# A change to a kernel

A Trainium2 kernel in Tile. Each change is traced through the code before it is run; then its result is given, and at the end why.

## The inputs

From the reference program:

~~~python
D_MODEL = 1024
BATCH = 1
SEQ = 128
DEPTH = 1
DEC_BATCH = 1
DEC_SEQ = 1024
PAST_LEN = 128
GRID_W = 64
MIX_WIDTH = D_MODEL
LRU_WIDTH = MIX_WIDTH // 2
LRU_BLOCKS = 8
LRU_BLOCK_W = LRU_WIDTH // LRU_BLOCKS
LRU_CONV_WIDTH = 4
LRU_CONV_PAD_LEFT = 2
LRU_C = 8.0
RET_WIDTH = MIX_WIDTH - LRU_WIDTH
RET_HEADS = 4
RET_HEAD_DIM = RET_WIDTH // RET_HEADS
RET_CHUNK = 128
IN_WIDTH = 2 * LRU_WIDTH + 4 * RET_WIDTH
FFN_HIDDEN = ((8 * D_MODEL // 3 + 127) // 128) * 128
FFN_CONV_WIDTH = 3
N_MOD = 6
EPS = 1e-6
kernel_name = 'hymba_rglru_retention_convffn_dit_step'
~~~

The reference program's inputs, by name, type and shape:

~~~text
x_prompt: float32 [1, 128, 1024]
x_sample: float32 [1, 1024, 1024]
state_lru_fw: float32 [1, 1, 512]
state_lru_bw: float32 [1, 1, 512]
state_ret_fw: float32 [1, 1, 4, 128, 128]
state_ret_bw: float32 [1, 1, 4, 128, 128]
c: float32 [1, 1024]
c_ctx: float32 [1024]
norm1_w: float32 [1, 1024]
w_mod: float32 [1, 1024, 6144]
b_mod: float32 [1, 6144]
w_in: float32 [1, 1024, 3072]
lru_conv_w: float32 [1, 4, 512]
lru_conv_b: float32 [1, 512]
lru_wa_fw: float32 [1, 8, 64, 64]
lru_ba_fw: float32 [1, 512]
lru_wx_fw: float32 [1, 8, 64, 64]
lru_bx_fw: float32 [1, 512]
lru_lambda_fw: float32 [1, 512]
lru_wa_bw: float32 [1, 8, 64, 64]
lru_ba_bw: float32 [1, 512]
lru_wx_bw: float32 [1, 8, 64, 64]
lru_bx_bw: float32 [1, 512]
lru_lambda_bw: float32 [1, 512]
ret_decay_fw: float32 [1, 4]
ret_decay_bw: float32 [1, 4]
ret_gn_w: float32 [1, 512]
w_out: float32 [1, 1024, 1024]
norm2_w: float32 [1, 1024]
ffn_w_gate: float32 [1, 1024, 2816]
ffn_w_up: float32 [1, 1024, 2816]
ffn_conv_w: float32 [1, 3, 3, 2816]
ffn_conv_b: float32 [1, 2816]
ffn_w_down: float32 [1, 2816, 1024]
final_norm_w: float32 [1024]
~~~

## The kernel

This version passes the check below. Parts that the changes do not touch are left out, as marked.

~~~python
import numpy as np
import concourse.bass as bass
import concourse.tile as tile
from concourse import mybir
F32 = mybir.dt.float32
F32R = mybir.dt.float32r
BF16 = mybir.dt.bfloat16
AF = mybir.ActivationFunctionType
ALU = mybir.AluOpType
MUL, ADD, SUB = ALU.mult, ALU.add, ALU.subtract
D = 1024
T = 1152
NB = 3
BW = 384
NT = 9
KD = 8
LW = 512
FH = 2816
NF = 22
EPS = 1e-6
U = T
HW = U + 16
P_N1, P_N2, P_CW, P_CB, P_GB, P_LAM, P_H0, P_GN = 0, 8, 16, 32, 36, 52, 385, 68
P_BM, P_FW, P_FB, P_NE, P_DL, P_C, P_BG = 72, 104, 302, 324, 352, 353, 369
NP = 393
SEQ = ('c1 m0 p0 x0 h0 m1 x1 h1 m2 x2 w1 c0 m3 x3 m4 x4 w2 m5 x5 l0 m6 x6 w3 p1 m7 x7 | '
       'y0 s0 t1 y1 s1 t2 l1 y2 s2 t3 y3 s3 t4 y4 s4 t5 y5 s5 t6 y6 s6 t7 y7 s7 t8 t0')
WARM, NU, CD = 4, 14, 1
PIN0 = True
PIN1 = False
PINH = True
PINS = False
G0 = 0
ND = (0, 6)
CPIN = ()
M0 = 9
FB = (6, 0, 1)
EXTRA = ((4, 'l', 0), (20, 'g', 0))
PA, PB = (), ()
PINL = True
PRE = (10, 300, 100)
PM = [(m, k) for m in (1, 2, 3) for k in range(0, 8, 2)]
TORD = (1, 2, 3, 0, 4, 5, 6, 7, 8)
ORDER = ("R0 L0 R0 L0 R0 L0 R0 R0 R1 L1 L0 R1 R0 L1 L1 R1 R1 R1 R1 L2 "
         "R2 L1 R2 L2 R2 R3 L2 R2 R2 R2 R3 L3 R3 R3 L3 R3 L3 R3 L2 L3")
FIRST = (0, 12, 16, 8)
class Rot:
    def __init__(self, views):
        self.v, self.i = views, -1
    def __call__(self):
        self.i += 1
        return self.v[self.i % len(self.v)]
def body(tc, I, O):
    nc = tc.nc
    V, S, G, PE, Q = nc.vector, nc.scalar, nc.gpsimd, nc.tensor, nc.sync
    from contextlib import ExitStack
    ctx = ExitStack()
    with ctx:
        cp_ = ctx.enter_context(tc.tile_pool(name="cst", bufs=1))
        wp = ctx.enter_context(tc.tile_pool(name="wp", bufs=1))
        hp = ctx.enter_context(tc.tile_pool(name="hp", bufs=16))
        pp = ctx.enter_context(tc.tile_pool(name="pp", bufs=1, space=bass.MemoryType.PSUM))
        dp = ctx.enter_context(tc.tile_pool(name="dp", bufs=1, space=bass.MemoryType.DRAM))
        ps = pp.tile([128, 8, 512], F32, name="ps")
        ysc = dp.tile([NT, KD, 128, 128], F32, name="ysc")
        x2sc = dp.tile([NT, 128, D], F32, name="x2sc")
        rvec = dp.tile([2, 4, 128], F32, name="rvec")
        tvec = dp.tile([4, 256], F32, name="tvec")
        mrow = dp.tile([2, 2, D], F32, name="mrow")
        def new(n):
            uid[0] += 1
            return cp_.tile([128, n], F32, name="c%d" % uid[0])
        uid = [0]
        ident, par = new(128), new(NP)
        Ac2, Bc2 = new(16), new(16)
        stat, mh = new(32), new(8)
        nlru, b1c, gcol = new(8), new(16), new(16)
        def wr():
            return wp.tile([128, 1024], F32, name="wr", tag="wr", bufs=4)
        def wh():
            return wp.tile([128, 1024], F32R, name="wh", tag="wh", bufs=3)
        def wl():
            return wp.tile([128, 1024], F32R, name="wl", tag="wl", bufs=3)
        def wg():
            return wp.tile([128, 1024], F32, name="wg", tag="g", bufs=2)
        def wt():
            return wp.tile([128, 1024], F32, name="wt", tag="wt", bufs=2)
        def ht_(n=U, dt=F32R, name="h", h0=0):
            return hp.tile([128, HW], dt, name=name, tag="h")[:, h0:h0 + n]
        pj = tc.tile_pool(name="pj", bufs=1)
        pq = pj.__enter__()
        def u_(name, n=U, dt=F32):
            return pq.tile([128, n], dt, name=name, tag="u", bufs=NU)
        def t_(name, n, bufs):
            return pq.tile([128, n], F32, name=name, tag=name, bufs=bufs)
        Ac1, Bc1, rcol, ecol, negsp, halfsp, mc = (
            t_(n, w, 1) for n, w in (("Ac1", 16), ("Bc1", 16), ("rcol", 28), ("ecol", 28), ("negsp", 8), ("halfsp", 8), ("mc", 64)))
        def pc(o, n=1):
            return par[:, o:o + n]
        hh = [ht_(U + 2, name="hh", h0=HW - U - 2) for _ in range(KD)]
        hl = [ht_(U + 2, name="hl", h0=HW - U - 2) for _ in range(KD)]
        def b3(v):
            return v.rearrange("p (b n) -> p b n", b=NB)
        def psg(b0):
            return ps[:, b0:b0 + NB, 0:BW]
        gb = Rot([0, 3])
        sbk = Rot([6, 7])
        def mm(out, l, r, start, stop):
            PE.matmul(out, l, r, start=start, stop=stop, skip_group_check=True)
        after, last_load = None, [None]
        def prep(src, n=1024, new=None):
            with tc.high_priority(offset=PREP):
                raw, h, l = (a()[:, :n] for a in new or (wr, wh, wl))
                with tc.issue_after(after) if after else ExitStack():
                    last_load[0] = Q.dma_start(raw, src)
                S.activation(h, raw, AF.Copy)
                G.tensor_tensor(l, raw, h.bitcast(F32), SUB)
            return h, l
        def cols(b, shift):
            return slice(b * BW, (b + 1) * BW) if not shift else slice(0 if b == 0 else 2 + b * BW, 2 + (b + 1) * BW)
        def gemm_T(b0, w, xh, xl, shift=False):
            h, l = (a.rearrange("p (k m) -> p k m", m=128) for a in w)
            nk = len(xh)
            for k in range(nk):
                for i, (a, x) in enumerate(((h, xh), (h, xl), (l, xh))):
                    for b in range(NB):
                        o = slice(2 if shift and b else 0, BW + 2 if shift else BW)
                        mm(ps[:, b0 + b, o], a[:, k, :], x[k][:, cols(b, shift)],
                           k == 0 and i == 0, k == nk - 1 and i == 2)
        def mj():
            return pq.tile([128, D], BF16, name="mj")
        def order():
            return tc.issue_after(after) if after else ExitStack()
        def crow_load(c):
            with order():
                ld = Q.dma_start(crow[c], I["crow"][:, c * D:(c + 1) * D].to_broadcast([128, D]))
            S.activation(crow[c], crow[c], AF.Silu)
            return ld
        xs, xb, msc, msh = {}, {}, {}, {}
        def x_load(k):
            xs[k] = u_("xs")[:, BW:]
            with order():
                return Q.dma_start(xs[k], I["xt"][k, :, BW:])
        def y_load(k):
            xb[k] = t_(*YT[k])
            with order():
                return Q.dma_start(xb[k], I["xt"][k, :, :BW])
        def mod_load(k):
            msc[k] = wg() if k % 2 else wr()
            with order():
                return Q.dma_start(msc[k], I["wm"][0, k])
        def shift_load(k):
            msh[k] = wr()
            with order():
                return Q.dma_start(msh[k], I["wms"][k])
        def tok_load(t):
            raw = wg()
            with order():
                ld = Q.dma_start(raw, I["x"][t * 128:(t + 1) * 128])
            S.activation(raw, raw, AF.Square, accum_out=stat[:, t:t + 1])
            return ld
        def par_load(i):
            with order():
                return Q.dma_start(ident, I["ident"]) if i else Q.dma_start(par, I["par"])
        YT = [(n, BW, c) for n, c in (("kb", 2), ("qf", 1), ("qb", 1), ("am", 1), ("kb", 2), ("qf", 1), ("qb", 1), ("am", 1))]
        crow = [wt() for c in range(2)]
# ... lines 167 to 170 left out
        for _ in range(WARM):
# ... lines 172 to 175 left out
        PREP = 0
        wf, wf0, wx = [], [], []
        def wf_load(p, v=slice(0, D)):
            if v.start == 0:
                wf0.append(u_("wraw")[:, :D])
            with order():
                return Q.dma_start(wf0[p][:, v], I["wfirst"][p, :, v])
        def half_load(i):
            return wf_load(0, slice(i * 512, (i + 1) * 512))
        def wf_prep(k):
            p, v = k // 2, slice(k % 2 * 512, (k % 2 + 1) * 512)
            if k % 2 == 0:
                wf.append((wh(), wl()) if p < 3 else (u_("wf", D, F32R), u_("wf", D, F32R)))
            h, l = (a[:, v] for a in wf[p])
            S.activation(h, wf0[p][:, v], AF.Copy)
            tc.keep_in_program_order(V.tensor_tensor(l, wf0[p][:, v], h.bitcast(F32), SUB))
        def wl_load(i):
            raw = wr()
            wx.append(raw)
            with order():
                return Q.dma_start(raw, I["win"][EXTRA[i][0]])
        def wx_prep(i):
            h, l = u_("wf", D, F32R), u_("wf", D, F32R)
            wf.append((h, l))
            S.activation(h, wx[i], AF.Copy)
            tc.keep_in_program_order(V.tensor_tensor(l, wx[i], h.bitcast(F32), SUB))
        def loads(seq):
            nonlocal after
            for a in seq.split():
                ld = {"w": wf_load, "m": mod_load, "s": shift_load, "x": x_load, "y": y_load, "c": crow_load,
                      "p": par_load, "l": wl_load, "h": half_load, "t": tok_load}[a[0]](int(a[1])) or last_load[0]
                after = ld.ins
# ... lines 208 to 233 left out
        def cond(v, k):
            return v.rearrange("p (c k) -> p c k", c=2)[:, :, k]
        def mod_dot(dst, k, raw, rows, junk, pin=False, cs=(1, 0), pool=()):
            for c in cs:
                if c in pool:
                    G.tensor_tensor(raw, raw, rows[c], MUL)
                    S.activation(raw, raw, AF.Copy, accum_out=dst[:, 8 * c + k:8 * c + k + 1])
                    continue
                i = V.scalar_tensor_tensor(junk if c == 1 else raw, raw, 1.0, rows[c], MUL, MUL,
                                           accum_out=dst[:, 8 * c + k:8 * c + k + 1])
                if pin and c == cs[0]:
                    tc.keep_in_program_order(i)
# ... lines 246 to 249 left out
        SS = u_("ss")
        def scale(k, c, pin=False):
            mod_dot(Ac1, k, msc[k], crow, mj(), pin, cs=(c,), pool=(0,) if k in PA else ())
            a = Ac1[:, 8 * c + k:8 * c + k + 1]
            S.activation(a, a, AF.Identity, bias=nb[:, k:k + 1], scale=pc(P_N1 + k))
        def shift(k):
            mod_dot(Bc1, k, msh[k], crow, mj(), pool=(0,) if k in PB else ())
            sh, bm = cond(Bc1, k), pc(P_BM + 8 + k)
            S.activation(hh[k][:, 0:2], sh, AF.Identity, bias=bm)
            V.scalar_tensor_tensor(hl[k][:, 0:2], sh, bm, hh[k][:, 0:2].bitcast(F32), ADD, SUB)
        def modulate(k, c, src, lo, hi, pin=False):
            sc = Ac1[:, 8 * c + k:8 * c + k + 1]
            h = hh[k][:, 2 + lo:2 + hi]
            S.activation(h, src, AF.Copy, scale=sc)
            i = V.scalar_tensor_tensor(hl[k][:, 2 + lo:2 + hi], src, sc, h.bitcast(F32), MUL, SUB)
            if pin:
                tc.keep_in_program_order(i)
        def norm(blks, b):
# ... lines 268 to 277 left out
            S.activation(r.rearrange("p (b n) -> p b n", b=n), ps[:, b:b + n, 0:BW], AF.Copy)
        def m_const(i, kind, c, src):
            d = mc[:, 2 * i:2 * i + 2]
            S.activation(d, src, AF.Copy, scale=128.0 ** -0.5 if kind == "k" else 1.0)
            if kind != "x":
                return [d]
            e = mc[:, 48 + 2 * c:50 + 2 * c]
            V.tensor_scalar(e, d, pc(P_CW + 8 + c), pc(P_CB + c), MUL, ADD)
            return [e, d]
        def m_func(kind, c):
            f = {"l": AF.Gelu_apprx_tanh, "g": AF.Silu}.get(kind, AF.Identity)
            sc = 128.0 ** -0.5 if kind == "k" else 1.0
            return ((f, pc(P_CW + 8 + c)), (f, 1.0)) if kind == "x" else ((f, sc),)
        def m_finish(kind, c, dst, cs, pin=False):
            for e, (d, (f, sc)) in enumerate(zip(dst, m_func(kind, c))):
                for n, v in enumerate((slice(0, 128), slice(128, T))):
                    i = S.activation(d[:, v], dst[-1][:, v], f, bias=cs[e][:, n:n + 1], scale=sc)
                    if pin:
                        tc.keep_in_program_order(i)
        def w_first(j, k):
            if j >= 4:
                return [v[:, k * 128:(k + 1) * 128] for v in wf[j]]
            return [v.rearrange("p (k j m) -> p k j m", k=2, j=4)[:, k % 2, j] for v in wf[k // 2]]
        def part(k, js, blks, bank, by_tile):
            prod = [(j, i, w, x) for j in js for i, (w, x) in enumerate(zip((0, 0, 1), (hh, hl, hh)))]
            prod = [p + (blk,) for p in (prod if by_tile else sorted(prod, key=lambda q: q[1])) for blk in blks]
            for j, i, w, x, blk in sorted(prod, key=lambda q: (q[1], q[4])) if k == 0 and len(blks) == 2 else prod:
                mm(ps[:, bank(j, blk), 2 if blk else 0:BW + 2], w_first(j, k)[w], x[k][:, cols(blk, True)],
                   k == 0 and i == 0, k == KD - 1 and i == 2)
        def sample(k):
            for lo, hi in ((BW, 2 * BW), (2 * BW, T)) if k == 0 else ((BW, T),):
                modulate(k, 1, xs[k][:, lo - BW:hi - BW], lo, hi, PINH)
        def block0(k):
            modulate(k, 0, xb[k][:, 0:128], 0, 128)
            modulate(k, 1, xb[k][:, 128:], 128, BW)
            shift(k)
# ... lines 314 to 331 left out
        FK = tuple(zip(FIRST, "xkvq", (0,) * 4)) + EXTRA
        def raw_out(i, b):
            S.activation(early[i][-1][:, BW:].rearrange("p (b n) -> p b n", b=2), ps[:, b:b + 2, 2:BW + 2], AF.Copy)
# ... lines 335 to 367 left out
        for _ in range(G0):
# ... lines 369 to 381 left out
        def mtile(i, kind, c):
# ... lines 383 to 393 left out
            return dst
        def mod_bg(m, k, dst, rows, junk, raw, pin=False):
            with tc.issue_after(after) if after and m < 4 else ExitStack():
                Q.dma_start(raw, I["wm"][m, k])
            mod_dot(dst, k, raw, rows, junk, pin, pool=(0,) if (m, k) in PM else ())
        def mod_gate(g, grow):
            for c in range(2):
                v = gcol[:, 8 * c:8 * c + 8]
                V.tensor_tensor(v, v, pc(P_BG + 8 * g, 8), ADD)
            b = sbk()
            PE.transpose(ps[0:16, b, 0:128], gcol, ident)
            S.activation(grow[0:16, 0:128], ps[0:16, b, 0:128], AF.Copy)
            Q.dma_start(mrow[g].rearrange("c (k n) -> (c k) n", n=128), grow[0:16, 0:128])
# ... lines 407 to 417 left out
        def lru(c):
# ... lines 419 to 429 left out
            gw = [a.rearrange("p (g m) -> p g m", m=128) for a in wgt]
            def gate(i, dst):
                g = gb()
                gemm_T(g, (gw[0][:, i, :], gw[1][:, i, :]), [xh], [xl])
                S.activation(b3(dst), psg(g), AF.Sigmoid, bias=pc(P_GB + 4 * i + c))
# ... lines 435 to 470 left out
        def ret(h):
            RK, = mtile(12 + h, "k", h)
            yield
            RV, = mtile(16 + h, "v", h)
            yield
            RVN, RSB, RSF = (u_(n) for n in ("rvn", "rsb", "rsf"))
# ... lines 477 to 485 left out
            SB, SF = (v[:, 0:1024].rearrange("p (c e) -> p c e", e=128) for v in (RSB, RSF))
# ... lines 487 to 526 left out
            RQ, = mtile(8 + h, "q", h)
            yield
            RG, = mtile(20 + h, "g", h)
            yield
            for blk in range(3):
# ... lines 532 to 542 left out
                for i in range(3):
                    t = 3 * blk + i
                    c = t - 1
                    o = ps[:, bo, i * 128:(i + 1) * 128]
                    mm(o, tl(am, i), tl(RVN, t), True, c < 0)
                    if c >= 0:
                        mm(o, tl(qb, i), SB[:, c], False, False)
                        mm(o, tl(qf, i), SF[:, c], False, True)
                on = t_("kb", BW, 2)
                bnst, bnag, gsc = t_("bnst", 18, 2), t_("bnag", 6, 2), t_("gsc", 8, 2)
# ... lines 553 to 557 left out
                var, rstd = gsc[:, 0:3], gsc[:, 3:6]
                V.tensor_scalar(var, ag[:, :, 1], EPS, None, ADD)
                G.tensor_tensor(rstd, var, mh[:, 0:3], ALU.pow)
                for i in range(3):
                    V.tensor_scalar(tl(on, i), ps[:, bo, i * 128:(i + 1) * 128], bnag[:, 2 * i:2 * i + 1],
                                    rstd[:, i:i + 1], SUB, MUL)
                b = sbk()
                for i in range(3):
                    PE.transpose(ps[:, b, i * 128:(i + 1) * 128], tl(on, i), ident)
                sl = slice(blk * BW, (blk + 1) * BW)
                V.scalar_tensor_tensor(RG[:, sl], ps[:, b, 0:BW], pc(P_GN + h), RG[:, sl], MUL, MUL)
                Q.dma_start(ysc[3 * blk:3 * blk + 3, 2 * h + 1].rearrange("t p i -> p t i"),
                            RG[:, sl].rearrange("p (t i) -> p t i", i=128))
            yield
        gens = {"LR"[i] + str(c): f(c) for c in range(4) for i, f in enumerate((lru, ret))}
        for i, g in enumerate(ORDER.split()):
            PREP = PRE[1] if i >= PRE[0] else PRE[2]
            next(gens[g])
            if i >= M0:
                mod_step()
        assert not todo
        Q.dma_start(O["nlru"], nlru)
        mod_gate(0, t_("so", 128, 1))
        g1 = [wg(), wg()]
        pj.__exit__(None, None, None)
        fp = ctx.enter_context(tc.tile_pool(name="fp", bufs=1))
        h2 = [fp.tile([128, KD, U], F32R, name="h2%d" % i) for i in range(2)]
        h2h, h2l = ([v[:, k, :] for k in range(KD)] for v in h2)
        woh = [ht_(D, name="woh") for _ in range(KD)]
        wol = [ht_(D, name="wol") for _ in range(KD)]
        Y = {}
        def y_load(t, part):
            if part == 0:
                Y[t] = (wh(), wl())
            y, (h, l) = wr(), Y[t]
            sl = slice(0, 768) if part == 0 else slice(768, 1024)
            ks = slice(0, 6) if part == 0 else slice(6, 8)
            Q.dma_start(y[:, sl].rearrange("p (k i) -> p k i", i=128), ysc[t, ks].rearrange("k p i -> p k i"))
            S.activation(h[:, sl], y[:, sl], AF.Copy)
            V.tensor_tensor(l[:, sl], y[:, sl], h[:, sl].bitcast(F32), SUB)
        def wo_prep(k):
            raw = wr()
            Q.dma_start(raw, I["wout"][k])
            S.activation(woh[k], raw, AF.Copy)
            G.tensor_tensor(wol[k], raw, woh[k].bitcast(F32), SUB)
        def nat(pair, xh, xl, w_h, w_l, first, last, hs=(0, 1)):
            for h in hs:
                for i, (a, w) in enumerate(((xh, w_h), (xh, w_l), (xl, w_h))):
                    mm(ps[:, pair + h, :], a, w[:, h * 512:(h + 1) * 512], first and i == 0, last and i == 2)
        def y_mm(t, k, pair):
            h, l = Y[t]
            sl = slice(k * 128, (k + 1) * 128)
            nat(pair, h[:, sl], l[:, sl], woh[k], wol[k], k == 0, k == KD - 1)
        def post(t, pair):
            xv = wr()
            Q.dma_start(xv, I["x"][t * 128:(t + 1) * 128])
            tm = wt()
            c = 0 if t == 0 else 1
            V.tensor_tensor(tm.rearrange("p (h n) -> p h n", h=2), ps[:, pair:pair + 2, :],
                            g1[c].rearrange("p (h n) -> p h n", h=2), MUL)
            V.tensor_tensor(xv, xv, tm, ADD)
            Q.dma_start(x2sc[t], xv)
            ss, rs = stat[:, t:t + 1], stat[:, 16 + t:17 + t]
            S.activation(tm, xv, AF.Square, accum_out=ss)
            V.tensor_scalar(ss, ss, 1.0 / D, EPS, MUL, ADD)
            G.tensor_tensor(rs, ss, mh[:, 0:1], ALU.pow)
            V.tensor_scalar(tm, xv, rs, None, MUL)
            ht = fp.tile([128, KD, 128], F32, name="ht", tag="ht")
            for q in range(2):
                b = sbk()
                for i in range(4):
                    k = 4 * q + i
                    PE.transpose(ps[:, b, i * 128:(i + 1) * 128], tm[:, k * 128:(k + 1) * 128], ident)
                for i in range(4):
                    k = 4 * q + i
                    S.activation(ht[:, k], ps[:, b, i * 128:(i + 1) * 128], AF.Identity,
                                 bias=Bc2[:, 8 * c + k:8 * c + k + 1], scale=Ac2[:, 8 * c + k:8 * c + k + 1])
            w = [v[:, :, t * 128:(t + 1) * 128] for v in h2]
            V.tensor_copy(w[0], ht)
            V.tensor_tensor(w[1], ht, w[0].bitcast(F32), SUB)
        pr = Rot([0, 2, 4])
        for c in range(2):
            Q.dma_start(g1[c], mrow[0, c:c + 1].to_broadcast([128, D]))
        pairs = {}
        for t in range(3):
            pairs[t] = pr()
            y_load(t, 0)
        for k in range(6):
            wo_prep(k)
            for t in range(3):
                y_mm(t, k, pairs[t])
        wo_prep(6)
        wo_prep(7)
        for t in range(3):
            y_load(t, 1)
            for k in (6, 7):
                y_mm(t, k, pairs[t])
            post(t, pairs[t])
        y_load(3, 0)
        for t in range(3, NT):
            p_ = pr()
            if t + 1 < NT:
                y_load(t + 1, 0)
            y_load(t, 1)
            for k in range(KD):
                y_mm(t, k, p_)
            post(t, p_)
        acc = [ht_(D, F32, "acc") for t in range(NT)]
        A = [(ht_(name="ah"), ht_(name="al")) for _ in range(2)]
        gr, cvs = ht_(dt=F32, name="gr"), [ht_(dt=F32, name="cva") for _ in range(2)]
        rs3 = lambda v: v[:, 128:].rearrange("p (r c) -> p r c", c=64)
        def ffn_gate(n):
            cva = cvs[n % 2]
            w = prep(I["wffn"][n, 0])
            g = 0
            gemm_T(g, w, h2h, h2l)
            S.activation(b3(cva), psg(g), AF.Identity, bias=pc(P_FB + n), scale=pc(P_FW + 9 * n + 4))
            S.activation(b3(gr), psg(g), AF.Copy)
            gs, cs = rs3(gr), rs3(cva)
            for j in range(9):
                dr, dc = j // 3 - 1, j % 3 - 1
                if dr == 0 and dc == 0:
                    continue
                wt = pc(P_FW + 9 * n + j)
                rl, rh, cl, ch = max(0, -dr), 16 - max(0, dr), max(0, -dc), 64 - max(0, dc)
                o = cs[:, rl:rh, cl:ch]
                i = V.scalar_tensor_tensor(o, gs[:, rl + dr:rh + dr, cl + dc:ch + dc], wt, o, MUL, ADD)
                if n in CPIN and j == 0:
                    tc.keep_in_program_order(i)
                if dr == 0:
                    o = cva[:, max(0, -dc):128 - max(0, dc)]
                    V.scalar_tensor_tensor(o, gr[:, max(0, dc):128 - max(0, -dc)], wt, o, MUL, ADD)
            S.activation(cva, cva, AF.Gelu_apprx_tanh)
        def ffn_up(n):
            cva = cvs[n % 2]
            w = prep(I["wffn"][n, 1])
            g = 3
            gemm_T(g, w, h2h, h2l)
            with tc.high_priority(offset=150):
                V.tensor_tensor(b3(cva), b3(cva), psg(g), MUL)
            ah, al = A[n % 2] if n < NF - 1 else (h2h[0], h2l[0])
            S.activation(ah, cva, AF.Copy)
            V.tensor_tensor(al, cva, ah.bitcast(F32), SUB)
            return ah, al
        pf = Rot([6, 3, 0, 6, 3, 6, 0, 6, 0])
        AA = {}
        def down_mm(t, pair, n, w, first, last, hs=(0, 1)):
            ah, al = AA[n]
            sl = slice(t * 128, (t + 1) * 128)
            nat(pair, ah[:, sl], al[:, sl], w[0], w[1], first, last, hs)
        def hv(v):
            return v.rearrange("p (h n) -> p h n", h=2)
        def ffn_down(n):
            w = prep(I["wdown"][n])
            for t in range(NT):
                pair = pf()
                down_mm(t, pair, n, w, True, True)
                if n == 0:
                    V.tensor_copy(hv(acc[t]), ps[:, pair:pair + 2, :])
                else:
                    with tc.high_priority(offset=150):
                        V.tensor_tensor(hv(acc[t]), hv(acc[t]), ps[:, pair:pair + 2, :], ADD)
        ffn_gate(0)
        AA[0] = ffn_up(0)
        ffn_gate(1)
        ffn_down(0)
        ffn_gate(2)
        AA[1] = ffn_up(1)
        for n in range(2, NF):
            if n + 1 < NF:
                ffn_gate(n + 1)
            if n < NF - 2:
                ffn_down(n - 1)
            AA[n] = ffn_up(n)
            if n == 2:
                crow = [wt() for c in range(2)]
                for c in range(2):
                    crow_load(c)
            if 3 <= n < 11:
                mod_bg(4, n - 3, gcol, crow, fp.tile([128, D], BF16, name="mj2", tag="ht"), wr())
            if n == 11:
                mod_gate(1, wt())
                g2 = [wg(), wg()]
                for c in range(2):
                    Q.dma_start(g2[c], mrow[1, c:c + 1].to_broadcast([128, D]))
        fnw = wt()
        Q.dma_start(fnw, I["fnw"].to_broadcast([128, D]))
        def last_prep(n, h, l, fold):
            raw = wr()
            Q.dma_start(raw, I["wdown"][n])
            if fold:
                V.tensor_tensor(raw, raw, g2[1], MUL)
            S.activation(h, raw, AF.Copy)
            (G if fold else V).tensor_tensor(l, raw, h.bitcast(F32), SUB)
            return h, l
        def x2_add(t):
            x2 = wr()
            Q.dma_start(x2, x2sc[t])
            V.tensor_tensor(acc[t], acc[t], g2[0 if t == 0 else 1], MUL)
            V.tensor_tensor(acc[t], acc[t], x2, ADD)
        def out_tile(t, w, more=None):
            pair = pf()
            halves = 1 if t < NT - 1 else 2
            ss, rs = stat[:, t:t + 1], stat[:, 16 + t:17 + t]
            part = stat[:, 30:32]
            for h in range(halves):
                for i in range(3):
                    down_mm(t, pair, NF - 3 + i, w[i], i == 0, i == 2, (0, 1) if halves == 1 else (h,))
                sl = slice(0, D) if halves == 1 else slice(h * 512, (h + 1) * 512)
                p = ps[:, pair:pair + 2, :] if halves == 1 else ps[:, pair + h:pair + h + 1, :]
                v = lambda a: a[:, sl].rearrange("p (h n) -> p h n", n=512)
                with tc.high_priority(offset=150):
                    if t == 0:
                        tm = wr()
                        V.tensor_tensor(v(tm), p, v(g2[0]), MUL)
                        V.tensor_tensor(acc[t], acc[t], tm, ADD)
                    else:
                        V.tensor_tensor(v(acc[t]), v(acc[t]), p, ADD)
                S.activation(cvs[0][:, sl], acc[t][:, sl], AF.Square, scale=1.0 / 32,
                             accum_out=ss if halves == 1 else part[:, h:h + 1])
                if halves > 1 and h == 0:
                    G.tensor_tensor(cvs[1][:, sl], acc[t][:, sl], fnw[:, sl], MUL)
            if halves > 1:
                with tc.high_priority(offset=150):
                    V.scalar_tensor_tensor(ss, part[:, 0:1], EPS, part[:, 1:2], ADD, ADD)
                    G.tensor_tensor(rs, ss, mh[:, 0:1], ALU.pow)
            else:
                V.tensor_scalar(ss, ss, EPS, None, ADD)
                G.tensor_tensor(rs, ss, mh[:, 0:1], ALU.pow)
            dst = O["yp"] if t == 0 else O["ys"][(t - 1) * 128:t * 128]
            if halves > 1:
                S.activation(acc[t][:, 0:512], cvs[1][:, 0:512], AF.Copy, scale=rs)
            def finish(h, n, pin=False):
                sl = slice(h * n, (h + 1) * n)
                if halves == 1 or h:
                    i = V.scalar_tensor_tensor(acc[t][:, sl], acc[t][:, sl], rs, fnw[:, sl], MUL, MUL)
                    if pin:
                        tc.keep_in_program_order(i)
                Q.dma_start(dst[:, sl], acc[t][:, sl])
            if t == TORD[-2]:
                finish(0, 512)
                return lambda: finish(1, 512, True)
            if more:
                more()
            for h in range(halves):
                finish(h, D // halves)
        last = [last_prep(n, wh(), wl(), True) for n in range(NF - 3, NF)]
        tiles = TORD
        for t in tiles[:4]:
            x2_add(t)
        last0 = [last_prep(NF - 3 + i, h2h[1 + i][:, :D], h2l[1 + i][:, :D], False) for i in range(3)]
        for t in tiles[4:]:
            x2_add(t)
        more = None
        for t in tiles:
            more = out_tile(t, last if t else last0, more)
_OUTS = {"yp": (128, D), "ys": (1024, D), "nlru": (128, 8), "nret_fw": (4, 128, 128), "nret_bw": (4, 128, 128)}
def _pack(inputs):
    f = {k: np.asarray(v, dtype=np.asarray(v).dtype) for k, v in inputs.items()}
    col = lambda a, n: np.asarray(a).reshape(n, 128).T
    d = {}
    d["x"] = np.concatenate([f["x_prompt"][0], f["x_sample"][0]], 0)
    d["xt"] = d["x"].T.reshape(8, 128, T)
    par = np.zeros((128, NP), np.float32)
    def put(o, a):
        par[:, o:o + a.shape[1]] = a
    put(P_N1, col(f["norm1_w"][0], 8))
    put(P_N2, col(f["norm2_w"][0], 8))
    put(P_CW, col(f["lru_conv_w"][0], 16))
    put(P_CB, col(f["lru_conv_b"][0], 4))
    for i, n in enumerate(("lru_ba_fw", "lru_bx_fw", "lru_ba_bw", "lru_bx_bw")):
        put(P_GB + 4 * i, col(f[n][0], 4))
    for i, s in enumerate(("fw", "bw")):
        put(P_LAM + 4 * i, col(f["lru_lambda_" + s][0], 4))
        put(P_H0 + 4 * i, col(f["state_lru_" + s][0, 0], 4))
    put(P_LAM + 8, np.repeat(np.concatenate([f["ret_decay_fw"], f["ret_decay_bw"]], 1), 128, axis=0))
    put(P_GN, col(f["ret_gn_w"][0], 4))
    bm = f["b_mod"][0].reshape(6, D)
    for i, m in enumerate((1, 0, 3, 4)):
        put(P_BM + 8 * i, col(bm[m], 8))
    put(P_FW, f["ffn_conv_w"][0].reshape(9, NF, 128).transpose(2, 1, 0).reshape(128, 9 * NF))
    put(P_FB, col(f["ffn_conv_b"][0], NF))
    p = np.arange(128, dtype=np.float32)
    ne = np.stack([p + 1, 127 - p, 0 * p + 128, p + 1, 128 - p, p, 0 * p + 128], 1)
    put(P_NE, np.repeat(ne, 4, axis=1))
    par[127, P_DL] = 1.0
    for i, m in enumerate((2, 5)):
        put(P_BG + 8 * i, col(bm[m], 8))
    put(P_C, np.stack([col(f["c_ctx"], 8), col(f["c"][0], 8)], 2).reshape(128, 16))
    d["par"] = par
    d["ident"] = np.eye(128, dtype=np.float32)
    wm = f["w_mod"][0].reshape(D, 6, 8, 128).transpose(1, 2, 3, 0)
    d["wm"] = wm[[1, 3, 4, 2, 5]]
    d["wms"] = wm[0]
    d["crow"] = np.concatenate([f["c_ctx"], f["c"][0]]).reshape(1, 2 * D)
    d["win"] = f["w_in"][0].reshape(8, 128, 24, 128).transpose(2, 1, 0, 3).reshape(24, 128, 1024)
    d["wfirst"] = d["win"][list(FIRST)].reshape(4, 128, 4, 2, 128).transpose(2, 1, 3, 0, 4).reshape(4, 128, 1024)
    wg = np.zeros((4, 128, 4, 128), np.float32)
    for i, n in enumerate(("lru_wa_fw", "lru_wx_fw", "lru_wa_bw", "lru_wx_bw")):
        for b in range(8):
            s = 64 * (b % 2)
            wg[b // 2, s:s + 64, i, s:s + 64] = f[n][0, b]
    d["wgate"] = wg.reshape(4, 128, 512)
    d["sret"] = np.stack([f["state_ret_fw"][0, 0], f["state_ret_bw"][0, 0]])
    d["wout"] = f["w_out"][0].reshape(2, 4, 128, D).transpose(1, 0, 2, 3).reshape(8, 128, D)
    g, u = (f[n][0].reshape(8, 128, NF, 128).transpose(2, 1, 0, 3).reshape(NF, 128, 1024)
            for n in ("ffn_w_gate", "ffn_w_up"))
    d["wffn"] = np.stack([g, u], 1)
    d["wdown"] = f["ffn_w_down"][0].reshape(NF, 128, D)
    d["fnw"] = f["final_norm_w"].reshape(1, D)
    return {k: np.ascontiguousarray(v) for k, v in d.items()}
def kernel(**inputs):
# ... lines 870 to 873 left out
    I = {n: nc.dram_tensor("in_" + n, a.shape, mybir.dt.from_np(a.dtype), kind="ExternalInput").ap()
         for n, a in arrays.items()}
    O = {n: nc.dram_tensor("out_" + n, s, F32, kind="ExternalOutput").ap() for n, s in _OUTS.items()}
# ... lines 877 to 884 left out
~~~

## The check

Each version is built for the chip and then run in the instruction-level simulator with its race detector on. The run must end, and the outputs must be finite and agree with the reference within bounds. A version can fail by a data race, a semaphore race, a deadlock, NaN or inf, wrong values, a read of memory that it has not written, or a refusal by the build. The simulator fills memory that was never written with NaN and refuses most reads of bytes that still belong to an earlier tile. Tile gives a tile its slot at its first write; tiles of one tag take their slots in the order in which the code first writes them, while other ready work may be reordered; a deadlock over slots is found when the kernel is built.

## Change 1, to the kernel above

~~~diff
--- before.py
+++ after.py
@@ -20,6 +20,7 @@
 EPS = 1e-6
 U = T
 HW = U + 16
+FW, EV, FD = 200, 150, 100
 P_N1, P_N2, P_CW, P_CB, P_GB, P_LAM, P_H0, P_GN = 0, 8, 16, 32, 36, 52, 385, 68
 P_BM, P_FW, P_FB, P_NE, P_DL, P_C, P_BG = 72, 104, 302, 324, 352, 353, 369
 NP = 393
@@ -67,6 +68,8 @@
         rvec = dp.tile([2, 4, 128], F32, name="rvec")
         tvec = dp.tile([4, 256], F32, name="tvec")
         mrow = dp.tile([2, 2, D], F32, name="mrow")
+        hsc = dp.tile([6, 128, D], F32, name="hsc")
+        asc = dp.tile([NF, 128, T], F32, name="asc")
         def new(n):
             uid[0] += 1
             return cp_.tile([128, n], F32, name="c%d" % uid[0])
@@ -580,9 +583,10 @@
         mod_gate(0, t_("so", 128, 1))
         g1 = [wg(), wg()]
         pj.__exit__(None, None, None)
-        fp = ctx.enter_context(tc.tile_pool(name="fp", bufs=1))
-        h2 = [fp.tile([128, KD, U], F32R, name="h2%d" % i) for i in range(2)]
-        h2h, h2l = ([v[:, k, :] for k in range(KD)] for v in h2)
+        fpc = tc.tile_pool(name="fp", bufs=1)
+        fp = fpc.__enter__()
+        xb0 = [fp.tile([128, KD, BW], F32R, name="xb%d" % i) for i in range(2)]
+        xq = {q: [fp.tile([128, 4, BW], F32R, name="x%s%d" % (q, i)) for i in range(2)] for q in ("11", "21", "22")}
         woh = [ht_(D, name="woh") for _ in range(KD)]
         wol = [ht_(D, name="wol") for _ in range(KD)]
         Y = {}
@@ -632,9 +636,13 @@
                     k = 4 * q + i
                     S.activation(ht[:, k], ps[:, b, i * 128:(i + 1) * 128], AF.Identity,
                                  bias=Bc2[:, 8 * c + k:8 * c + k + 1], scale=Ac2[:, 8 * c + k:8 * c + k + 1])
-            w = [v[:, :, t * 128:(t + 1) * 128] for v in h2]
-            V.tensor_copy(w[0], ht)
-            V.tensor_tensor(w[1], ht, w[0].bitcast(F32), SUB)
+            sl = slice(t % 3 * 128, (t % 3 + 1) * 128)
+            parts = {0: ((xb0, ht),), 1: ((xq["11"], ht[:, 0:4]), (xq["21"], ht[:, 4:8])), 2: ((xq["22"], ht[:, 4:8]),)}
+            for (xh, xl), src in parts[t // 3]:
+                V.tensor_copy(xh[:, :, sl], src)
+                V.tensor_tensor(xl[:, :, sl], src, xh[:, :, sl].bitcast(F32), SUB)
+            if t >= 3:
+                Q.dma_start(hsc[t - 3].rearrange("p (k i) -> p k i", i=128), ht)
         pr = Rot([0, 2, 4])
         for c in range(2):
             Q.dma_start(g1[c], mrow[0, c:c + 1].to_broadcast([128, D]))
@@ -653,164 +661,224 @@
             for k in (6, 7):
                 y_mm(t, k, pairs[t])
             post(t, pairs[t])
-        y_load(3, 0)
-        for t in range(3, NT):
+        WO = (3, 6, 4, 7, 5, 8)
+        y_load(WO[0], 0)
+        for j, t in enumerate(WO):
             p_ = pr()
-            if t + 1 < NT:
-                y_load(t + 1, 0)
+            if j + 1 < len(WO):
+                y_load(WO[j + 1], 0)
             y_load(t, 1)
             for k in range(KD):
                 y_mm(t, k, p_)
             post(t, p_)
-        acc = [ht_(D, F32, "acc") for t in range(NT)]
-        A = [(ht_(name="ah"), ht_(name="al")) for _ in range(2)]
-        gr, cvs = ht_(dt=F32, name="gr"), [ht_(dt=F32, name="cva") for _ in range(2)]
+        t123 = [[ht_(name="t") for _ in range(2)] for _ in range(4)]
+        t4 = [ht_(name="t") for _ in range(3)]
+        gr = [ht_(dt=F32, name="gr") for _ in range(4)]
+        ga = [ht_(dt=F32, name="ga"), fp.tile([128, U], F32, name="ga")]
+        bw = lambda v, j: v[:, j * BW:(j + 1) * BW]
+        def xt(T, hl):
+            return [bw(t123[k][hl], T - 1) if T < 4 else bw(t4[(4 * hl + k) // 3], (4 * hl + k) % 3) for k in range(4)]
+        X = {q: [[v[:, k] for k in range(4)] for v in xq[q]] for q in xq}
+        X.update({"t%d" % T: [xt(T, hl) for hl in range(2)] for T in range(1, 5)})
+        X0 = [[v[:, k] for k in range(KD)] for v in xb0]
+        def t_build(i):
+            a, b = wg(), wg()
+            Q.dma_start(a, hsc[i])
+            Q.dma_start(b, hsc[3 + i])
+            a, b = (v.rearrange("p (k i) -> p k i", i=128) for v in (a, b))
+            tt = [wt().rearrange("p (k q i) -> p k q i", q=4, i=128) for _ in range(2)]
+            for j, t in enumerate(tt):
+                f, g = slice(2 * j, 2 * j + 2), slice(4 + 2 * j, 6 + 2 * j)
+                V.tensor_tensor(t[:, :, 0], b[:, f], a[:, f], SUB)
+                V.tensor_tensor(t[:, :, 1], b[:, g], t[:, :, 0], SUB)
+                V.tensor_tensor(t[:, :, 2], b[:, g], b[:, f], SUB)
+                V.tensor_tensor(t[:, :, 3], a[:, g], t[:, :, 1], SUB)
+            sl = slice(i * 128, (i + 1) * 128)
+            for k in range(4):
+                src = tt[k // 2][:, k % 2]
+                h, l = (v.rearrange("p (q n) -> p q n", n=BW)[:, :, sl] for v in t123[k])
+                S.activation(h, src[:, 0:3], AF.Copy)
+                V.tensor_tensor(l, src[:, 0:3], h.bitcast(F32), SUB)
+                h, l = X["t4"][0][k][:, sl], X["t4"][1][k][:, sl]
+                S.activation(h, src[:, 3], AF.Copy)
+                V.tensor_tensor(l, src[:, 3], h.bitcast(F32), SUB)
+        psf = ps.rearrange("p b n -> p (b n)")
+        cvp = psf[:, 0:U]
+        reg = Rot([psf[:, U:U + BW]] + [ps[:, b, 0:BW] for b in range(3, 8)])
         rs3 = lambda v: v[:, 128:].rearrange("p (r c) -> p r c", c=64)
-        def ffn_gate(n):
-            cva = cvs[n % 2]
-            w = prep(I["wffn"][n, 0])
-            g = 0
-            gemm_T(g, w, h2h, h2l)
-            S.activation(b3(cva), psg(g), AF.Identity, bias=pc(P_FB + n), scale=pc(P_FW + 9 * n + 4))
-            S.activation(b3(gr), psg(g), AF.Copy)
-            gs, cs = rs3(gr), rs3(cva)
+        def ffn_w(src1, src2):
+            hi = tc.high_priority(offset=FW)
+            hi.__enter__()
+            raw = [wr(), wr()]
+            for r, s_ in zip(raw, (src1, src2)):
+                Q.dma_start(r, s_)
+            a11, a12, a21, a22 = (r[:, j * 512:(j + 1) * 512] for r in raw for j in range(2))
+            s12, s34 = wr(), wr()
+            G.tensor_tensor(s12[:, :512], a21, a22, ADD)
+            G.tensor_tensor(s12[:, 512:], s12[:, :512], a11, SUB)
+            G.tensor_tensor(s34[:, :512], a11, a21, SUB)
+            G.tensor_tensor(s34[:, 512:], a12, s12[:, 512:], SUB)
+            out = []
+            for n, r in enumerate((raw[0], s12, s34, raw[1])):
+                if n % 3 == 0:
+                    h, l = wh(), wl()
+                else:
+                    h = wp.tile([128, 1024], F32R, name="sh", tag="g", bufs=2)
+                    l = wp.tile([128, 1024], F32R, name="sl", tag="wt", bufs=2)
+                S.activation(h, r, AF.Copy)
+                G.tensor_tensor(l, r, h.bitcast(F32), SUB)
+                out.append([v.rearrange("p (k m) -> p k m", m=128) for v in (h, l)])
+            hi.__exit__(None, None, None)
+            n1, s12, s34, n2 = out
+            f = lambda w, j: [v[:, 4 * j:4 * j + 4] for v in w]
+            return dict(n1=n1, n2=n2, a11=f(n1, 0), a12=f(n1, 1), a22=f(n2, 1), s1=f(s12, 0), s2=f(s12, 1),
+                        s3=f(s34, 0), s4=f(s34, 1))
+        def prod(o, w, x, first):
+            nk = len(x[0])
+            for k in range(nk):
+                for i, (a, b) in enumerate(((0, 0), (0, 1), (1, 0))):
+                    mm(o, w[a][:, k, :], x[b][k], first and k == 0 and i == 0, k == nk - 1 and i == 2)
+        def tmp(name):
+            return fp.tile([128, BW], F32, name=name, tag=name)
+        class Pair:
+            def __init__(self, w, d):
+                self.w, self.d = w, d
+            def b0(self, j):
+                o = reg()
+                prod(o, self.w["n%d" % (j + 1)], X0, True)
+                S.activation(bw(self.d[j], 0), o, AF.Copy)
+            def p1(self):
+                self.A = reg()
+                prod(self.A, self.w["a11"], X["11"], True)
+                self.p = tmp("p1")
+                S.activation(self.p, self.A, AF.Copy)
+            def p2(self):
+                prod(self.A, self.w["a12"], X["21"], False)
+                S.activation(bw(self.d[0], 1), self.A, AF.Copy)
+            def p6(self):
+                self.B = reg()
+                prod(self.B, self.w["s2"], X["t2"], True)
+                self.u = tmp("u6")
+                with tc.high_priority(offset=EV):
+                    V.tensor_tensor(self.u, self.p, self.B, ADD)
+            def p5(self):
+                self.C = reg()
+                prod(self.C, self.w["s1"], X["t1"], True)
+                self.v = tmp("u5")
+                with tc.high_priority(offset=EV):
+                    V.tensor_tensor(self.v, self.p, self.C, ADD)
+            def p7(self):
+                prod(self.B, self.w["s3"], X["t3"], False)
+                with tc.high_priority(offset=EV):
+                    V.tensor_tensor(bw(self.d[1], 2), self.v, self.B, ADD)
+            def p4(self):
+                prod(self.B, self.w["a22"], X["t4"], False)
+                with tc.high_priority(offset=EV):
+                    V.tensor_tensor(bw(self.d[1], 1), self.p, self.B, ADD)
+            def p3(self):
+                prod(self.C, self.w["s4"], X["22"], False)
+                with tc.high_priority(offset=EV):
+                    V.tensor_tensor(bw(self.d[0], 2), self.u, self.C, ADD)
+            def run(self, steps):
+                for s_ in steps.split():
+                    if s_ in "01":
+                        self.b0(int(s_))
+                    else:
+                        getattr(self, s_)()
+        STEPS = "p1 p6 p5 0 p7 p2 1 p4 p3"
+        def conv(n, g):
+            S.activation(cvp, g, AF.Identity, bias=pc(P_FB + n), scale=pc(P_FW + 9 * n + 4))
+            gs, cs = rs3(g), rs3(cvp)
             for j in range(9):
                 dr, dc = j // 3 - 1, j % 3 - 1
                 if dr == 0 and dc == 0:
                     continue
-                wt = pc(P_FW + 9 * n + j)
+                wt_ = pc(P_FW + 9 * n + j)
                 rl, rh, cl, ch = max(0, -dr), 16 - max(0, dr), max(0, -dc), 64 - max(0, dc)
                 o = cs[:, rl:rh, cl:ch]
-                i = V.scalar_tensor_tensor(o, gs[:, rl + dr:rh + dr, cl + dc:ch + dc], wt, o, MUL, ADD)
-                if n in CPIN and j == 0:
-                    tc.keep_in_program_order(i)
+                V.scalar_tensor_tensor(o, gs[:, rl + dr:rh + dr, cl + dc:ch + dc], wt_, o, MUL, ADD)
                 if dr == 0:
-                    o = cva[:, max(0, -dc):128 - max(0, dc)]
-                    V.scalar_tensor_tensor(o, gr[:, max(0, dc):128 - max(0, -dc)], wt, o, MUL, ADD)
-            S.activation(cva, cva, AF.Gelu_apprx_tanh)
-        def ffn_up(n):
-            cva = cvs[n % 2]
-            w = prep(I["wffn"][n, 1])
-            g = 3
-            gemm_T(g, w, h2h, h2l)
-            with tc.high_priority(offset=150):
-                V.tensor_tensor(b3(cva), b3(cva), psg(g), MUL)
-            ah, al = A[n % 2] if n < NF - 1 else (h2h[0], h2l[0])
-            S.activation(ah, cva, AF.Copy)
-            V.tensor_tensor(al, cva, ah.bitcast(F32), SUB)
-            return ah, al
-        pf = Rot([6, 3, 0, 6, 3, 6, 0, 6, 0])
-        AA = {}
-        def down_mm(t, pair, n, w, first, last, hs=(0, 1)):
-            ah, al = AA[n]
-            sl = slice(t * 128, (t + 1) * 128)
-            nat(pair, ah[:, sl], al[:, sl], w[0], w[1], first, last, hs)
-        def hv(v):
-            return v.rearrange("p (h n) -> p h n", h=2)
-        def ffn_down(n):
-            w = prep(I["wdown"][n])
-            for t in range(NT):
-                pair = pf()
-                down_mm(t, pair, n, w, True, True)
-                if n == 0:
-                    V.tensor_copy(hv(acc[t]), ps[:, pair:pair + 2, :])
-                else:
-                    with tc.high_priority(offset=150):
-                        V.tensor_tensor(hv(acc[t]), hv(acc[t]), ps[:, pair:pair + 2, :], ADD)
-        ffn_gate(0)
-        AA[0] = ffn_up(0)
-        ffn_gate(1)
-        ffn_down(0)
-        ffn_gate(2)
-        AA[1] = ffn_up(1)
-        for n in range(2, NF):
-            if n + 1 < NF:
-                ffn_gate(n + 1)
-            if n < NF - 2:
-                ffn_down(n - 1)
-            AA[n] = ffn_up(n)
-            if n == 2:
-                crow = [wt() for c in range(2)]
-                for c in range(2):
-                    crow_load(c)
-            if 3 <= n < 11:
-                mod_bg(4, n - 3, gcol, crow, fp.tile([128, D], BF16, name="mj2", tag="ht"), wr())
-            if n == 11:
-                mod_gate(1, wt())
-                g2 = [wg(), wg()]
-                for c in range(2):
-                    Q.dma_start(g2[c], mrow[1, c:c + 1].to_broadcast([128, D]))
-        fnw = wt()
-        Q.dma_start(fnw, I["fnw"].to_broadcast([128, D]))
-        def last_prep(n, h, l, fold):
-            raw = wr()
-            Q.dma_start(raw, I["wdown"][n])
-            if fold:
-                V.tensor_tensor(raw, raw, g2[1], MUL)
-            S.activation(h, raw, AF.Copy)
-            (G if fold else V).tensor_tensor(l, raw, h.bitcast(F32), SUB)
+                    o = cvp[:, max(0, -dc):128 - max(0, dc)]
+                    V.scalar_tensor_tensor(o, g[:, max(0, dc):128 - max(0, -dc)], wt_, o, MUL, ADD)
+            S.activation(ga[n % 2], cvp, AF.Gelu_apprx_tanh)
+        def gated(n, u):
+            V.tensor_tensor(ga[n % 2], ga[n % 2], u, MUL)
+            Q.dma_start(asc[n], ga[n % 2])
+        def ffn_pair(p, m):
+            return Pair(ffn_w(I["wffn"][2 * p, m], I["wffn"][2 * p + 1, m]), gr[2 * m:2 * m + 2])
+        for i in range(3):
+            t_build(i)
+        for p in range(NF // 2):
+            ffn_pair(p, 0).run(STEPS if p else "0 1 p1 p6 p5 p7 p2 p4 p3")
+            for j in range(2):
+                conv(2 * p + j, gr[j])
+            ffn_pair(p, 1).run(STEPS)
+            for j in range(2):
+                gated(2 * p + j, gr[2 + j])
+        fpc.__exit__(None, None, None)
+        p2 = ctx.enter_context(tc.tile_pool(name="p2", bufs=1))
+        n_ = lambda name, bufs=1, dt=F32: p2.tile([128, D], dt, name=name, tag=name, bufs=bufs)
+        hv = lambda v: v.rearrange("p (h n) -> p h n", n=512)
+        def a_prep(n, g):
+            a = ht_(dt=F32R, name="a")
+            raw, h, l = (bw(a, j) for j in range(3))
+            with tc.high_priority(offset=FD):
+                Q.dma_start(raw.bitcast(F32), asc[n][:, g * BW:(g + 1) * BW])
+                S.activation(h, raw.bitcast(F32), AF.Copy)
+                V.tensor_tensor(l, raw.bitcast(F32), h.bitcast(F32), SUB)
             return h, l
-        def x2_add(t):
-            x2 = wr()
-            Q.dma_start(x2, x2sc[t])
-            V.tensor_tensor(acc[t], acc[t], g2[0 if t == 0 else 1], MUL)
-            V.tensor_tensor(acc[t], acc[t], x2, ADD)
-        def out_tile(t, w, more=None):
-            pair = pf()
-            halves = 1 if t < NT - 1 else 2
+        crow = g2 = fnw = None
+        PREP = FD
+        def out_tile(t, pair):
+            halves = 2 if t == NT - 1 else 1
             ss, rs = stat[:, t:t + 1], stat[:, 16 + t:17 + t]
             part = stat[:, 30:32]
+            xv = n_("xv", 3)
+            Q.dma_start(xv, x2sc[t])
+            dst = O["yp"] if t == 0 else O["ys"][(t - 1) * 128:t * 128]
+            tm, sq = n_("tm", 3), n_("sq")
+            w = D // halves
             for h in range(halves):
-                for i in range(3):
-                    down_mm(t, pair, NF - 3 + i, w[i], i == 0, i == 2, (0, 1) if halves == 1 else (h,))
-                sl = slice(0, D) if halves == 1 else slice(h * 512, (h + 1) * 512)
-                p = ps[:, pair:pair + 2, :] if halves == 1 else ps[:, pair + h:pair + h + 1, :]
-                v = lambda a: a[:, sl].rearrange("p (h n) -> p h n", n=512)
-                with tc.high_priority(offset=150):
-                    if t == 0:
-                        tm = wr()
-                        V.tensor_tensor(v(tm), p, v(g2[0]), MUL)
-                        V.tensor_tensor(acc[t], acc[t], tm, ADD)
-                    else:
-                        V.tensor_tensor(v(acc[t]), v(acc[t]), p, ADD)
-                S.activation(cvs[0][:, sl], acc[t][:, sl], AF.Square, scale=1.0 / 32,
+                sl = slice(h * w, (h + 1) * w)
+                with tc.high_priority(offset=EV):
+                    V.tensor_tensor(hv(tm[:, sl]), ps[:, pair + h * (halves - 1):pair + h + 3 - halves, :],
+                                    hv(g2[0 if t == 0 else 1][:, sl]), MUL)
+                    V.tensor_tensor(tm[:, sl], tm[:, sl], xv[:, sl], ADD)
+                S.activation(sq[:, sl], tm[:, sl], AF.Square, scale=1.0 / 32,
                              accum_out=ss if halves == 1 else part[:, h:h + 1])
-                if halves > 1 and h == 0:
-                    G.tensor_tensor(cvs[1][:, sl], acc[t][:, sl], fnw[:, sl], MUL)
             if halves > 1:
-                with tc.high_priority(offset=150):
-                    V.scalar_tensor_tensor(ss, part[:, 0:1], EPS, part[:, 1:2], ADD, ADD)
-                    G.tensor_tensor(rs, ss, mh[:, 0:1], ALU.pow)
+                V.scalar_tensor_tensor(ss, part[:, 0:1], EPS, part[:, 1:2], ADD, ADD)
             else:
                 V.tensor_scalar(ss, ss, EPS, None, ADD)
-                G.tensor_tensor(rs, ss, mh[:, 0:1], ALU.pow)
-            dst = O["yp"] if t == 0 else O["ys"][(t - 1) * 128:t * 128]
-            if halves > 1:
-                S.activation(acc[t][:, 0:512], cvs[1][:, 0:512], AF.Copy, scale=rs)
-            def finish(h, n, pin=False):
-                sl = slice(h * n, (h + 1) * n)
-                if halves == 1 or h:
-                    i = V.scalar_tensor_tensor(acc[t][:, sl], acc[t][:, sl], rs, fnw[:, sl], MUL, MUL)
-                    if pin:
-                        tc.keep_in_program_order(i)
-                Q.dma_start(dst[:, sl], acc[t][:, sl])
-            if t == TORD[-2]:
-                finish(0, 512)
-                return lambda: finish(1, 512, True)
-            if more:
-                more()
+            G.tensor_tensor(rs, ss, mh[:, 0:1], ALU.pow)
             for h in range(halves):
-                finish(h, D // halves)
-        last = [last_prep(n, wh(), wl(), True) for n in range(NF - 3, NF)]
-        tiles = TORD
-        for t in tiles[:4]:
-            x2_add(t)
-        last0 = [last_prep(NF - 3 + i, h2h[1 + i][:, :D], h2l[1 + i][:, :D], False) for i in range(3)]
-        for t in tiles[4:]:
-            x2_add(t)
-        more = None
-        for t in tiles:
-            more = out_tile(t, last if t else last0, more)
+                sl = slice(h * w, (h + 1) * w)
+                V.scalar_tensor_tensor(tm[:, sl], tm[:, sl], rs, fnw[:, sl], MUL, MUL)
+                Q.dma_start(dst[:, sl], tm[:, sl])
+        pd = Rot([0, 2, 4, 6])
+        for g in range(3):
+            pairs = [pd() for _ in range(3)]
+            for n in range(NF):
+                w = prep(I["wdown"][n])
+                ah, al = a_prep(n, g)
+                for i in range(3):
+                    sl = slice(i * 128, (i + 1) * 128)
+                    nat(pairs[i], ah[:, sl], al[:, sl], w[0], w[1], n == 0, n == NF - 1)
+                if g == 0 and n == 3:
+                    crow = [n_("crow", 2) for c in range(2)]
+                    for c in range(2):
+                        crow_load(c)
+                if g == 0 and 4 <= n < 12:
+                    mod_bg(4, n - 4, gcol, crow, n_("mj2", 1, BF16), n_("mw", 2))
+                if g == 0 and n == 12:
+                    mod_gate(1, n_("sq"))
+                    g2 = [n_("g2", 2), n_("g2", 2)]
+                    for c in range(2):
+                        Q.dma_start(g2[c], mrow[1, c:c + 1].to_broadcast([128, D]))
+                    fnw = n_("fnw")
+                    Q.dma_start(fnw, I["fnw"].to_broadcast([128, D]))
+            for i in range(3):
+                out_tile(3 * g + i, pairs[i])
 _OUTS = {"yp": (128, D), "ys": (1024, D), "nlru": (128, 8), "nret_fw": (4, 128, 128), "nret_bw": (4, 128, 128)}
 def _pack(inputs):
     f = {k: np.asarray(v, dtype=np.asarray(v).dtype) for k, v in inputs.items()}
~~~

### Trace

1. The diff, hunk by hunk.
 - Constants `FW, EV, FD = 200, 150, 100`.
 - DRAM tiles `hsc` [6,128,1024] and `asc` [22,128,1152] in `dp`.
 - Pool `fp` is entered by hand. `h2` gives way to `xb0` (2 tiles of 8x384) and `xq` (6 tiles of 4x384).
 - `post` splits `ht` into these tiles and stores it to `hsc[t - 3]` for t >= 3.
 - The order of the wout tiles becomes 3, 6, 4, 7, 5, 8.
 - New `h` tag tiles: `t123`, `t4`, `gr`, `ga`. `t_build` uses tags `g` and `wt`.
 - PSUM views `cvp` and `reg`; weight sums in `ffn_w`; class `Pair`; `conv` accumulating in PSUM; `gated` storing to `asc`.
 - Pool `p2`, `a_prep`, and down products accumulated over all 22 n in PSUM, with a new `out_tile`.

2. Is each part of the modulated input written before use? For t = 0, 1, 2, `t // 3` is 0 and `xb0` gets columns 0, 128, 256 of all 8 k. For t = 3, 4, 5, `xq["11"]` gets `ht[:, 0:4]` and `xq["21"]` gets `ht[:, 4:8]`. For t = 6, 7, 8, `xq["22"]` gets `ht[:, 4:8]`. Half 0 of block 2 has no direct copy. It is used only inside T1 and T3, which take it from `hsc[3 + i]`. The `hsc` indices run 0 to 5 against 6 rows, and each [128,1024] row is viewed as (k i), which matches `ht`.

3. `WO`: `y_load(3, 0)`, then `y_load(6, 0)`, `y_load(3, 1)`, the products of 3 and `post(3)`. The last trip is t = 8 with no further load. Two `Y` entries live at once fit in 3 `wh` and 3 `wl` slots. Every t from 3 to 8 occurs once.

4. `t_build(i)`: with a = B.1 and b = B.2 for token tile i, f gives k 0-1 then 2-3, and g gives k 4-5 then 6-7.
 - T1 = b[f] - a[f] = B12 - B11. T2 = b[g] - T1. T3 = b[g] - b[f]. The fourth is a[g] - T2 = B21 - T2, the opposite sign of the usual T4.
 - Shapes: `wt()` is 2 x 4 x 128 = 1024, and `t[:, :, 0]` is [128,2,128], as is `b[:, f]`.
 - `src[:, 0:3]` is [128,3,128] against `t123` viewed as 3 x 384 and cut to 128.
 - `t4` index (4*hl + k) runs 0 to 7, in 3 tiles of three 384-column parts. The last is tile 2, part 1, ending at column 768.
 The three trips cover columns 0 to 383 of each part, so nothing the matmuls read is left unwritten.

5. Do the weight sums match? With `raw[0]` = a11|a12 and `raw[1]` = a21|a22, S1 = a21 + a22, S2 = S1 - a11, S3 = a11 - a21 and S4 = a12 - S2. The outputs are then:
 - `p2`: P1 + P2 = C11, into d[0] block 1.
 - `p7`: v + (P6 + P7) with v = P1 + P5, which is C22, into d[1] block 2.
 - `p4`: p + (P6 + P7 + P4'). P4' carries the flipped sign, so this is U3 - P4 = C21, into d[1] block 1.
 - `p3`: u + (P5 + P3) with u = P1 + P6, which is C12, into d[0] block 2.
 - `b0(0)` and `b0(1)` fill block 0 of both over all 8 k.
 All six blocks of two features are written. The algebra holds.

6. PSUM accumulation. `reg` has six places: columns 1152-1535 of the flat view (bank 2, columns 128-511) and banks 3 to 7. The first pair takes r0, r1 for the two `b0`, then A = r2, B = r3, C = r4. The next takes A = r5, B = r0, C = r1, then r2, r3. A pair uses five places, so none of its own is reused. Could another start clear A between `p1` and `p2`? The Trainium skill's PSUM page says a starting matmul clears bits over the whole bank. Each bank holds just one matmul region, and `cvp` in bank 2 is written only by ScalarE and VectorE, which do not alter the bits. Here the partial sum is read and then extended in that order: `S.activation(self.p, self.A, ...)` is a tracked read before the `p2` write.

7. Bank sharing of `cvp` (banks 0, 1 and columns 0-127 of bank 2) with r0: PE may fill r0 while VectorE convolves. Both are views of the single tile `ps`, and same-bank accesses of two engines within a tensor are serialised in program order, so no bank collision is left open. The operands in `conv` are `gs` in SBUF, a [P,1] scalar in SBUF, and `o` in PSUM as input and output: one PSUM tensor input, fp32 out. ScalarE writing three banks in one access: the Trainium skill does not say it is refused, and its free limit for PSUM is 4K. GpSimd operands in the new code (`ffn_w`, pow) are all in SBUF.

8. Slots. Tag `h` has 16: `t123` 8, `t4` 3, `gr` 4, `ga` 1 make 16. `woh` and `wol`, also 16, end with the last wout product, which precedes all of them. `ffn_w` holds 4 `wr` of 4, 2 of 3 `wh`, 2 of 3 `wl`, 2 of 2 `g` and 2 of 2 `wt`. Can it block itself? `s12` and `s34` need only the two raw tiles, and splitting needs no fifth `wr`. The next pair's `sh` waits for this pair's products, none of which waits on the next pair. `t_build` uses 2 `g` and 2 `wt`, and `g1` has its last read in `post(8)`. The single `p1`, `u6`, `u5` tiles are last read in `p4`, `p3`, `p7`, before the next pair writes them. No circular wait appears.

9. Space. `fp`: 24576 + 36864 + 4096 (`ht`) + 4608 (`ga`) + 4608 (temporaries) = 74752, against 73728 + 4096 = 77824 before. `p2`: crow, g2 and mw 24576, mj2 2048, sq 4096, xv and tm 24576, fnw 4096, in total 59392. Both are below the 77824 before.

10. `conv` and `gated`: n = 0 uses `gr[0]` to `ga[0]`, n = 1 uses `gr[1]` to `ga[1]`. The up values arrive in `gr[2]`, `gr[3]`. The last trip, p = 10, stores asc[20] and asc[21]. The next `ga[0]` write follows the DMA read of it by tracking. All 22 rows of `asc` are written in full before `a_prep`'s reads in code order.

11. Down phase. Pairs: g = 0 has 0, 2, 4; g = 1 has 6, 0, 2; g = 2 has 4, 6, 0. Each half has its own bank, started at n = 0, i = 0 and ended at n = 21. The transpose in `mod_gate(1, ...)` at g = 0, n = 12 uses bank 6 or 7, outside 0-5, so no open sum is cleared. `crow` is set at n = 3, `mod_bg` runs n = 4 to 11 for k 0 to 7, and `g2` and `fnw` are set at n = 12, before the first `out_tile`.

12. `a_prep`: one F32R tile of 1152 columns in three parts, with `raw.bitcast(F32)` as DMA destination, so source and destination are both fp32 and the Sync queue does not cast. Would a float32r producer rule object to fp32 bytes in the tile? The matmul reads only `h` and `l`, written as F32R by ScalarE and VectorE. A rule applied to the whole tile would be builder behaviour not shown, so some doubt stays.

13. `out_tile`: for t < 8 the slice is `pair:pair + 2`. For t = 8 it is `pair:pair + 1`, then `pair + 1:pair + 2`. The value is ps*g2 + x2, the mean square uses scale 1/32, and then EPS, pow and `fnw` follow, equal to the old formula. Column 30-31 partials do not meet columns 16-24. `"p1" in "01"` is false, so `run` dispatches properly, and `PREP = FD` reaches `prep` as the variable of `body`.

14. Weighing: no fault is established. The riskiest new access is r0 beside `cvp` in bank 2, closed by both being views of `ps` and by `cvp` never being a matmul output. Remaining doubts are the multi-bank ScalarE write, the mixed-type tile of `a_prep`, and slightly larger rounding from the sums, which the split into `h` and `l` keeps small. A pass is expected.

Verdict before the run: it passes the check (chance of passing: 80 in 100).

### Result

The version passed the check.

## Why change 1 passed

A near version deadlocked:

~~~text
DeadlockException: Deadlock detected!
Tile wg_4667 (needed by I-4669, InstDMACopy from kernel.py::686) is waiting for a slot of tag 'g' of pool 'wp' (bufs=2); all of that tag's slots are held by sh_4605, sh_4609.
Tile p1_4913 (needed by I-4914, InstActivation from kernel.py::754) is waiting for a slot of tag 'p1' (without tag= or offset=, a tile's tag is its name) of pool 'fp' (bufs=1); all of that tag's slots are held by p1_4769.
Tile wh_5059 (needed by I-5061, InstActivation from kernel.py::728) is waiting for a slot of tag 'wh' (without tag= or offset=, a tile's tag is its name) of pool 'wp' (bufs=3); all of that tag's slots are held by wh_4613, wh_4885, wh_4897.
[cut]
~~~

From that version to this one:

~~~diff
--- before.py
+++ after.py
@@ -807,17 +807,11 @@
         def ffn_pair(p, m):
             return Pair(ffn_w(I["wffn"][2 * p, m], I["wffn"][2 * p + 1, m]), gr[2 * m:2 * m + 2])
-        g0 = ffn_pair(0, 0)
-        g0.run("0 1")
         for i in range(3):
             t_build(i)
-        g0.run("p1 p2" if False else "p1 p6 p5 p7 p2 p4 p3")
         for p in range(NF // 2):
-            if p:
-                g0 = ffn_pair(p, 0)
-                g0.run(STEPS)
+            ffn_pair(p, 0).run(STEPS if p else "0 1 p1 p6 p5 p7 p2 p4 p3")
             for j in range(2):
                 conv(2 * p + j, gr[j])
-            u0 = ffn_pair(p, 1)
-            u0.run(STEPS)
+            ffn_pair(p, 1).run(STEPS)
             for j in range(2):
                 gated(2 * p + j, gr[2 + j])
~~~

The order over tag `g` is the easiest thing to break. `t_build` allocates `wg()` twice per trip, and each `ffn_w` places its two `sh` tiles in the same two slots. In the passing code the loop `for i in range(3): t_build(i)` comes before every `ffn_pair`, so all `wg` tiles are first written and released before `sh`. The `sh` tiles are read by `p6`, `p5`, `p7` and `p3`, and by then the `t` inputs do not depend on a later `g` slot.

The near version ran `g0 = ffn_pair(0, 0)` first. Its message says that `wg_4667` waits for tag `g`, with both slots held by `sh_4605` and `sh_4609`. Those two are freed only after the products of `s12` and `s34`. `p6`, `p5` and `p7` read `X["t2"]`, `X["t1"]` and `X["t3"]`, which `t_build` makes from the waiting `wg` tiles, so the cycle closes. The waits of `p1_4913` and `wh_5059` likely follow from it. By the code, tag `wt` has the same shape, with `sl` against `wt()`; the printed part of the message does not name it.

The deciding rule is stated with the check and shown by the message: tiles of one tag take slots in code order of first write.

The trace in hindsight. The forecast was right. Step 8 decided it only in part: it counted two `g` and two `wt` for both `t_build` and `ffn_w` and found "No circular wait appears", but never said that `t_build` must precede the first `ffn_w`. Step 14 ranked bank 2 as riskiest, while the near run points to tag `g`. The pass settles, for the build and simulator, the three-bank ScalarE write, the mixed tile of `a_prep` and the rounding. On the chip: not run. The left-out lines decided nothing.

To carry over. When a new stage borrows slots of a tag that an earlier helper also uses, check that the helper's tiles come first in code order if the stage's last readers need the helper's results.
